# A change to a kernel

A Trainium2 kernel in raw Bass. Each change is traced through the code before it is run; then its result is given, and at the end why.

## The inputs

From the reference program:

~~~python
D_MODEL = 1024
BATCH = 1
SEQ = 512
DEPTH = 2
CONV_GROUPS = 8
CONV_GROUP_DIM = 64
CONV_DIM = CONV_GROUPS * CONV_GROUP_DIM
CONV_WIDTH = 3
GLA_HEADS = 4
GLA_DK = 64
GLA_DV = 128
GLA_RANK = 16
GLA_TAU = 16.0
GLA_CHUNK = 64
SWA_HEADS = 8
SWA_KV_HEADS = 2
SWA_HEAD_DIM = 64
SWA_WINDOW = 128
SWA_BLOCK = 128
ROPE_THETA = 500000.0
ROPE_DIM = SWA_HEAD_DIM // 4
N_BRANCHES = 3
BRANCH_WIDTH = 512
D_FF = 4 * D_MODEL
NORM_EPS = 1e-6
SPLITS = (CONV_DIM, CONV_DIM, CONV_DIM,
          GLA_HEADS * GLA_DK, GLA_HEADS * GLA_DK, GLA_HEADS * GLA_DV, GLA_HEADS * GLA_DV, GLA_RANK,
          SWA_HEADS * SWA_HEAD_DIM, SWA_KV_HEADS * SWA_HEAD_DIM, SWA_KV_HEADS * SWA_HEAD_DIM,
          N_BRANCHES * D_MODEL)
N_IN = sum(SPLITS)
kernel_name = "hybrid_conv_gla_swa_parallel_gated"
_drawn_inputs = setup_inputs
def setup_inputs(seed: int = 0) -> dict:
    key = jax.random.key(seed)
    ks = jax.random.split(key, 20)
    f32 = jnp.float32
    nrm = lambda k, shape, scale: jax.random.normal(k, shape, f32) * scale
    x = jax.random.normal(ks[0], (BATCH, SEQ, D_MODEL), f32)
    positions = jnp.broadcast_to(jnp.arange(SEQ, dtype=jnp.int32)[None, :], (BATCH, SEQ))
    return {
        "x": x,
        "positions": positions,
        "norm1_w": 1.0 + nrm(ks[1], (DEPTH, D_MODEL), 0.02),
        "w_in": nrm(ks[2], (DEPTH, D_MODEL, N_IN), D_MODEL ** -0.5),
        "conv_w": nrm(ks[3], (DEPTH, CONV_WIDTH, CONV_DIM), CONV_WIDTH ** -0.5),
        "conv_b": nrm(ks[4], (DEPTH, CONV_DIM), 0.02),
        "gla_wa2": nrm(ks[5], (DEPTH, GLA_RANK, GLA_HEADS * GLA_DK), GLA_RANK ** -0.5),
        "gla_ba": nrm(ks[6], (DEPTH, GLA_HEADS * GLA_DK), 0.1),
        "gla_onorm_w": 1.0 + nrm(ks[7], (DEPTH, GLA_DV), 0.02),
        "q_norm_w": 1.0 + nrm(ks[8], (DEPTH, SWA_HEAD_DIM), 0.02),
        "k_norm_w": 1.0 + nrm(ks[9], (DEPTH, SWA_HEAD_DIM), 0.02),
        "sinks": nrm(ks[10], (DEPTH, SWA_HEADS), 0.5),
        "w_branch": nrm(ks[11], (DEPTH, N_BRANCHES, BRANCH_WIDTH, D_MODEL), BRANCH_WIDTH ** -0.5),
        "w_o": nrm(ks[12], (DEPTH, D_MODEL, D_MODEL), D_MODEL ** -0.5),
        "norm2_w": 1.0 + nrm(ks[13], (DEPTH, D_MODEL), 0.02),
        "w_up": nrm(ks[14], (DEPTH, D_MODEL, D_FF), D_MODEL ** -0.5),
        "w_down": nrm(ks[15], (DEPTH, D_FF, D_MODEL), D_FF ** -0.5),
    }
def setup_inputs(seed=0):
    import zlib
    import numpy as np
    out = dict(_drawn_inputs(seed))
    spreads = {}
    factors = {'conv_b': 4.375,
     'gla_ba': 2.973,
     'gla_onorm_w': 6.801,
     'q_norm_w': 8.0,
     'k_norm_w': 8.0,
     'sinks': 56.848}
    for name, (base, spread) in spreads.items():
        noise = np.random.default_rng([zlib.crc32(name.encode()), seed]).standard_normal(out[name].shape)
        drawn = base * np.exp(spread * noise) if base else spread * noise
        out[name] = __import__('jax').numpy.asarray(drawn.astype(out[name].dtype))
    for name, factor in factors.items():
        out[name] = (out[name] * factor).astype(out[name].dtype)
    return out
~~~

## The kernel

This version passes the check below. Parts that the changes do not touch are left out, as marked.

~~~python
import concourse.bass as bass
from concourse import mybir
from contextlib import ExitStack
import numpy as np
D_MODEL, SEQ, DEPTH = 1024, 512, 2
P = 128
KT = D_MODEL // P
TT = SEQ // P
CONV_DIM, GLA_HEADS, GLA_DK, GLA_DV, GLA_RANK, GLA_CHUNK = 512, 4, 64, 128, 16, 64
SWA_HEADS, SWA_KV, SWA_DIM = 8, 2, 64
N_BRANCH, BRANCH_W, D_FF = 3, 512, 4096
BK = BRANCH_W // P
CHUNKS = SEQ // GLA_CHUNK
EPS = 1e-6
SIZES = dict(cx=CONV_DIM, cb=CONV_DIM, cc=CONV_DIM, gq=256, gk=256, gv=512, gr=512, ga=GLA_RANK,
             sq=512, sk=128, sv=128, gates=N_BRANCH * D_MODEL)
COL = {}
for _name, _n in SIZES.items():
    COL[_name] = sum(SIZES[x] for x in list(SIZES)[:len(COL)])
SLAB_COLS = 256
KVA_COLS = 256
QUARTERS = 4
SPLIT = 4
AHEAD = 3
FIRST = ("gq0", "gq1")
TOKEN_KINDS = ("kva", "sq", "gv", "gr", "wa", "wb", "db", "da")
PRODUCTS = 7
PRODUCT = (0, 4, 5, 2, 3, 1, 6)
PLACE = [PRODUCT.index(i) for i in range(PRODUCTS)]
PAIRS = 2
PROJ = ([f"gq{i}" for i in range(2)] + [f"gk{i}" for i in range(2)]
        + [f"{kind}{i}" for kind in ("kva", "sq", "gv", "gr", "cx", "cc", "cb") for i in range(4)])
GATES = [f"{kind}{8 * g + 4 * half + i}" for g in range(N_BRANCH) for half in range(2)
         for kind in ("gate", "br") for i in range(4)]
W_O = [f"{kind}{i}" for kind in ("wa", "wb") for i in range(4)]
MLP = [u for q in range(QUARTERS) for u in [f"up{8 * q + i}" for i in range(8)]
       + ([f"dn{14 * q + i}" for i in range(PRODUCTS * PAIRS)] if q < QUARTERS - 1 else
          [f"{half}{i}" for half in ("db", "da") for i in range(4)])]
LAYER = PROJ + GATES + W_O + MLP
UNIT = {u: i for i, u in enumerate(LAYER)}
UNITS = len(LAYER)
def step_of(word):
    return word.rstrip("0123456789"), int("0" + word[len(word.rstrip("0123456789")):])
def pieces_of(word):
    unit, _, some = word.partition(".")
    whole = range(TT) if step_of(unit)[0] in TOKEN_KINDS else range(2)
    return unit, [int(c) for c in some] if some else list(whole)
PE_ORDER = """gq0.0 gq1.0 UT0 UT1 gk0.0 UT2 UT3 gk1.0 gq0.1 gq1.1 NROW gk0.1 gk1.1 kva0 kva1 kva2 kva3 sq0.012 AT sq0.3 sq1.0 ZA
# ... lines 49 to 52 left out
ACT_ORDER = """+gk1 UT0 UT1 ss0 UT2 UT3 ss1 ss2 ss3 +kva0 +kva1 attz +kva2 +kva3 +sq0 +sq1 +sq2 kva0 kva1 kva2 kva3 +sq3 +gv0 ZA +gv1
# ... lines 54 to 57 left out
DVE_ORDER = """+gk1 UT0 UT1 UT2 UT3 RN +kva0 NROW gk0 +kva1 +kva2 gk1 +kva3 +sq0 +sq1 +sq2 kva0 kva1 kva2 kva3 +sq3 AT +gv0 ZA ZB
# ... lines 59 to 62 left out
PE_LATE = """wa0 wa1 wa2 wa3 wb0.01 V0 V1 V2 V3 wb0.23 wb1 wb2 wb3 up0.0 V4 V5 V6 V7 up1.0 up2.0 up3.0 up0.1 up1.1 up2.1 up3.1 up4
# ... lines 64 to 67 left out
ACT_LATE = """+wa3 +wb0 +wb1 +wb2 +wb3 V0 V1 V2 V3 +up0 +up1 +up2 sq0 sq1 +up3 sq2 V4 V5 V6 V7 sq3 +up4 rl0 hh0 +up5 rl1 +up6 rl2
# ... lines 69 to 75 left out
DVE_LATE = """+wa3 +wb0 +wb1 ra0 +wb2 ra1 ra2 ra3 +wb3 V0 V1 V2 V3 +up0 +up1 ta0 +up2 rb0 rb1 rb2 rb3 +up3 ta1 V4 V5 V6 V7 RM +up4
# ... lines 77 to 86 left out
SLAB = {}
# ... lines 88 to 95 left out
SLABS = len(set(SLAB.values()))
ACC_BANKS = {}
# ... lines 98 to 112 left out
ACC_USE, ACC_USES = {}, [0] * 4
# ... lines 114 to 117 left out
TILE_OF = {}
# ... lines 119 to 121 left out
TILES = sum(len(ACC_BANKS[k]) - 1 for k in TILE_OF)
FILL = {}
def add_fills(layer, words):
    for word in words:
        FILL[layer, word] = len(FILL)
add_fills(0, [f"UT{k}" for k in range(KT // 2, KT)])
for _l in range(DEPTH):
    for _word in PE_ORDER:
        _name = pieces_of(_word)[0]
        _kind, _i = step_of(_name)
        if _name in UNIT:
            continue
        if _kind in ("KV", "SC", "ZA", "ATT", "GO"):
            add_fills(_l, [f"{_word}a", f"{_word}b"])
# ... lines 136 to 142 left out
X_TILES = [(_t, _half) for _half in (1, 0) for _t in range(TT)]
X_RIGHT = TT
PC = dict(cw=0, cb=12, ba=16, on=18, qn=19, kn=19 + SWA_DIM, sink=19 + 2 * SWA_DIM)
N_PARAMS = 19 + 2 * SWA_DIM + SWA_HEADS
ROPE_HALF = SWA_DIM // 4 // 2
CC = dict(ident=0, invf=128, ones=136, scan=137, swam=649)
N_CONST = 905
HEADS_Q = SWA_HEADS + SWA_KV
PARAM_DMAS = 3
TWO_PI = 6.283185307179586
PI_1, PI_2 = 6.28125, 0.001934051513671875
PI_3 = TWO_PI - PI_1 - PI_2
ROUND = 1.5 * 2.0 ** 23
def hybrid_trunk(nc, x, positions, params, w_in, gla_wa2, w_branch, w_o, w_up, w_down, norms, consts, gmask, out):
    f32, f32r, i32 = mybir.dt.float32, mybir.dt.float32r, mybir.dt.int32
    ALU, ACT, AX = mybir.AluOpType, mybir.ActivationFunctionType, mybir.AxisListType
    ctx = ExitStack()
    with ctx:
        TILE = 2048
        BASE = -(-nc.sbuf_base // 64) * 64
        def at(name, tile, shape, dt=f32, extra=0):
            return nc.alloc_sbuf_tensor_at(name, [P] + shape, dt, offset=BASE + tile * TILE + extra)
# ... lines 165 to 176 left out
        S = at("gla_states", 48, [2, CHUNKS, P])
        gq = at("gla_q", 52, [2, SEQ])
        gk = at("gla_k", 54, [2, SEQ])
        gb = at("gla_b", 56, [2, SEQ])
# ... lines 181 to 187 left out
        mixed = at("mixed", 72, [KT, SEQ])
        vt = at("gla_v_tokens", 72, [TT, SEQ])
        attm = at("gla_att", 76, [GLA_HEADS, TT, P])
        sm = [at(f"probs{i}", 80 + 2 * i, [4, 2 * P]) for i in range(2)]
        gt = at("gate_tanh", 84, [4, SEQ])
# ... lines 193 to 199 left out
        T = [T3[:, i, :] for i in range(3)]
# ... lines 201 to 219 left out
        def after(name, shape, dt=f32):
            nonlocal o
            t = nc.alloc_sbuf_tensor_at(name, [P] + shape, dt, offset=BASE + o)
            o += -(-4 * int(np.prod(shape)) // 64) * 64
            return t
# ... lines 225 to 242 left out
        rsh = after("rsqrt_tokens_half", [TT])
        ssq = after("squares_qk", [TT, HEADS_Q])
        fq = after("factors_qk", [TT, HEADS_Q])
        sso = after("squares_o_sums", [TT, GLA_HEADS])
        fo = after("factors_o", [TT, GLA_HEADS])
        xss = after("squares_x_sums", [TT])
        rsq2 = after("rsqrt_tokens_mlp_sq", [TT])
        ident, ones = cst[:, 0:P], cst[:, CC["ones"]:CC["ones"] + 1]
        invf = cst[:, CC["invf"]:CC["invf"] + ROPE_HALF]
        scanm = cst[:, CC["scan"]:CC["scan"] + SEQ]
        swam = cst[:, CC["swam"]:CC["swam"] + 2 * P]
        neg4, d4, sum4, es4, den4 = ([small[:, 8 * i + 4 * j:8 * i + 4 * j + 4] for j in range(2)] for i in range(5))
        m4, one_col, zero_col = small[:, 40:44], small[:, 45:46], small[:, 46:47]
        acc = [ctx.enter_context(nc.psum_tensor(f"acc{i}", [P, SEQ], f32)) for i in range(4)]
        bank = [ctx.enter_context(nc.psum_tensor(f"bank{i}", [P, SEQ], f32)) for i in range(4)]
        def sem(name):
            return ctx.enter_context(nc.semaphore(name))
        in_full, masks_full, pos_full, gm_full, nw_full, par_full, out_full = map(
            sem, "in_full masks_full pos_full gm_full nw_full par_full out_full".split())
        x_full = [sem(f"x_full{i}") for i in range(TT)]
        x_right = [sem(f"x_right{i}") for i in range(TT)]
        raw_full = [sem(f"raw_full{i}") for i in range(2)]
        raw_free = [sem(f"raw_free{i}") for i in range(2)]
        down_full = [sem(f"down_full{i}") for i in range(PAIRS)]
        down_free = [sem(f"down_free{i}") for i in range(PAIRS)]
        acc_free = [sem(f"acc_free{i}") for i in range(4)]
        bank_free = [sem(f"bank_free{i}") for i in range(4)]
        (par_free, hi_done, lo_done, unit_done, tile_done, bank_full, ready0, rs_ready, a_ready, ga_ready,
         z_biased, softplus_ready, b_ready, gla_exps, gla_qk, kva_read, sq_sq, sq_summed, v_ready, gr_tanh, rg_ready,
         kendT_ready, att_ready, states_ready, yo_sq, yo_summed, ytok_ready, gla_hi, ygla_ready, q_roped, qT_ready,
         conv_val, conv_hi, yconv_ready, pv_hi, yswa_ready, scores_ready, exps_ready, den_ready,
         probs_ready, pprev_ready, pcur_ready, gate_scaled, gate_ready, mixed_done, mx_hi, mx_ready, x_upd,
         x_summed, u_hi, u_ready, hid_val, hid_hi, hid_ready, sums_val, sums_hi, sums_ready, diff_val, diff_hi,
         diff_ready, b12_summed, b11_summed, b21_summed, b22_summed, angle_ready, sines_ready, first_full, first_hi, first_lo) = map(sem, """
         par_free hi_done lo_done unit_done tile_done bank_full ready0 rs_ready a_ready ga_ready
         z_biased softplus_ready b_ready gla_exps gla_qk kva_read sq_sq sq_summed v_ready gr_tanh rg_ready
         kendT_ready att_ready states_ready yo_sq yo_summed ytok_ready gla_hi ygla_ready q_roped qT_ready
         conv_val conv_hi yconv_ready pv_hi yswa_ready scores_ready exps_ready den_ready
         probs_ready pprev_ready pcur_ready gate_scaled gate_ready mixed_done mx_hi mx_ready x_upd
         x_summed u_hi u_ready hid_val hid_hi hid_ready sums_val sums_hi sums_ready diff_val diff_hi
         diff_ready b12_summed b11_summed b21_summed b22_summed angle_ready sines_ready first_full first_hi first_lo""".split())
        UNIT_CREDIT = SPLIT
        def unit_at(l, u):
            return l * UNITS + UNIT[u]
        def ahead(l, u):
            n = unit_at(l, u) + AHEAD
            return (n // UNITS, LAYER[n % UNITS]) if n < DEPTH * UNITS else None
        def by_rows(u):
            kind, _ = step_of(u)
            return kind in TOKEN_KINDS or kind == "dn"
        def k_tiles(u):
            return BK if step_of(u)[0] == "br" else KT
        def slab_count(l, u):
            return (l * SLABS + SLAB[u]) // 2 + 1
        def slab_ends(u):
            kind, i = step_of(u)
            return i % 4 == 3 if kind == "br" else UNIT[u] % 2 == 1
        def down_block(i, pair):
            product, d = PRODUCT[i % PRODUCTS], down[pair]
            row, col = ((0, 0), (1, 0), (0, 0), (1, 1), (0, 1), (1, 1), (1, 0))[product]
            return d[:, :, row, col * SEQ:(col + 1) * SEQ]
        def raw_view(u):
            kind, i = step_of(u)
            if kind == "dn":
                return down_block(i // 2, i % 2)
            if kind in ("da", "db"):
                return down[i % 2][:, :, i // 2, SEQ * (kind == "db"):SEQ * (kind == "db") + SEQ]
            slot = SLAB[u] % 2
            if kind in TOKEN_KINDS:
                return (raw_kv if kind == "kva" else raw4)[slot][:, i % 2 * 2:i % 2 * 2 + 2, :]
            if kind == "br":
                return raw4[slot][:, :, i % 4 * P:i % 4 * P + P]
            return raw[slot][:, :, UNIT[u] % 2 * P:UNIT[u] % 2 * P + P]
        def split_view(high, u, l=0):
            if by_rows(u):
                w = (wh_rows if high else wl_rows)[unit_at(l, u) % SPLIT]
                return w[:, :, 0:KVA_COLS] if u.startswith("kva") else w[:]
            return (wh if high else wl)[unit_at(l, u) % SPLIT][:, 0:k_tiles(u), :]
        def split_ga(high, u, l=0):
            return (wh_rows if high else wl_rows)[unit_at(l, u) % SPLIT][:, :, KVA_COLS:KVA_COLS + GLA_RANK]
        def raw_ga_view(u):
            return raw_ga[:, UNIT[u] % 4 * 2:UNIT[u] % 4 * 2 + 2, :]
        def done(engine, l, u):
            engine.wait_ge(unit_done, unit_at(l, u) + 1 + UNIT_CREDIT)
            b = ACC_BANKS[u][0]
            return acc[b], acc_free[b]
        def tile_ready(engine, l, key, t):
            banks = ACC_BANKS[key]
            if t < len(banks) - 1:
                engine.wait_ge(tile_done, l * TILES + TILE_OF[key] + t + 1)
            elif len(banks) == TT:
                engine.wait_ge(unit_done, unit_at(l, key + "3") + 1 + UNIT_CREDIT)
            else:
                engine.wait_ge(unit_done, unit_at(l, f"dn{2 * int(key[1:]) + 1}") + 1 + UNIT_CREDIT)
            return acc[banks[t]], acc_free[banks[t]]
        def u_count(l, second, k):
            return (2 * l + second) * KT + (k if second else (k + KT // 2) % KT) + 1
        block = ctx.enter_context(nc.Block())
        @block.sync
        def _(sp):
            sp.dma_start(cst[:, 0:CC["scan"]], consts[:, 0:CC["scan"]]).then_inc(in_full, 16)
            def load(l, u, source, into=None):
                slot = SLAB[u] % 2
                sp.wait_ge(raw_free[slot], slab_count(l, u))
                sp.dma_start(raw[slot][:] if into is None else into, source).then_inc(raw_full[slot], 16)
            def rows(w, l, first, k, col, n):
                return w[l, first:first + k * P, col:col + n].rearrange("(k p) n -> p k n", p=P)
            def project(l, u):
                kind, i = step_of(u)
                slot = SLAB[u] % 2
                if kind == "kva":
                    load(l, u, rows(w_in, l, i * 2 * P, BK, COL["sk"], KVA_COLS), raw_kv[slot][:])
                elif kind in TOKEN_KINDS:
                    load(l, u, rows(w_in, l, i * 2 * P, BK, COL[kind], 2 * SLAB_COLS), raw4[slot][:])
                else:
                    load(l, u, rows(w_in, l, 0, KT, COL[kind] + i * P, SLAB_COLS))
            def x_half(half):
                cols = slice(half * SEQ, (half + 1) * SEQ)
                for t in range(TT):
                    sp.dma_start(x_tok[:, t, cols], x[0, t * P:(t + 1) * P, cols]).then_inc((x_full, x_right)[half][t], 16)
            x_half(1)
            sp.wait_ge(raw_free[0], 1)
            sp.dma_start(raw[0][:, KT // 2:, :], rows(w_in, 0, KT // 2 * P, KT // 2, COL["gq"], SLAB_COLS)).then_inc(first_full, 16)
            x_half(0)
            sp.dma_start(raw[0][:, 0:KT // 2, :], rows(w_in, 0, 0, KT // 2, COL["gq"], SLAB_COLS)).then_inc(raw_full[0], 16)
            for l in range(DEPTH):
                if l:
# ... lines 370 to 398 left out
            for n in range(2 * TT):
                t, half = X_TILES[n]
                sp.wait_ge(x_upd, 16 * (DEPTH - 1) + 8 + n + 1)
                cols = slice(half * SEQ, (half + 1) * SEQ)
                sp.dma_start(out[0, t * P:(t + 1) * P, cols], x_tok[:, t, cols]).then_inc(out_full, 16)
            sp.wait_ge(out_full, 16 * 2 * TT)
        @block.tensor
        def _(pe):
            pe.sem_inc(unit_done, UNIT_CREDIT)
            pe.wait_ge(ready0, 1)
            def open_bank(l, name):
                f = FILL[l, name]
                pe.wait_ge(bank_free[f % 4], f // 4 + 1)
                return bank[f % 4]
            def open_acc(l, key, t=0):
                b = ACC_BANKS[key][t]
                pe.wait_ge(acc_free[b], l * ACC_USES[b] + ACC_USE[key, b])
                return acc[b]
            def unit(l, u, right, pieces=(0, 1), ready=None, ready_at=None, gate=None, back=False):
                n, slot, a = k_tiles(u), unit_at(l, u) % SPLIT, acc[ACC_BANKS[u][0]]
                order = [(k + n // 2) % n if back else k for k in range(n)]
                if 0 in pieces:
                    if l == 0 and u in FIRST:
                        pe.wait_ge(first_lo, FIRST.index(u) + 1)
                    else:
                        pe.wait_ge(lo_done, unit_at(l, u) + 1)
                    open_acc(l, u)
                elif l == 0 and u in FIRST:
                    pe.wait_ge(lo_done, unit_at(l, u) + 1)
                if gate is not None:
                    gate()
                for at_k in range(n // 2 * pieces[0], n // 2 * (pieces[-1] + 1)):
# ... lines 431 to 433 left out
                    right_h, right_l = right(k)
                    nc.tensor.matmul(a[:], wh[slot][:, k, :], right_h, start=at_k == 0, stop=False)
                    nc.tensor.matmul(a[:], wh[slot][:, k, :], right_l, start=False, stop=False)
                    last = nc.tensor.matmul(a[:], wl[slot][:, k, :], right_h, start=False, stop=at_k == n - 1)
                if 1 in pieces:
                    last.then_inc(unit_done, 1)
            def token_unit(l, u, left_h, left_l, tiles=range(TT), ready=None, ready_at=None):
# ... lines 441 to 447 left out
                for t in tiles:
                    if part == 0:
                        open_acc(l, kind, t)
                    s = slice(t * P, (t + 1) * P)
                    for row in range(2):
                        k = 2 * part + row
                        to = acc[t][:, 0:cols]
                        nc.tensor.matmul(to, left_h[:, k, s], h[:, row, 0:cols], start=k == 0, stop=False)
                        nc.tensor.matmul(to, left_l[:, k, s], h[:, row, 0:cols], start=False, stop=False)
                        last = nc.tensor.matmul(to, left_h[:, k, s], lo[:, row, 0:cols], start=False, stop=k == KT - 1)
                    if part == 3 and t < TT - 1:
                        last.then_inc(tile_done, 1)
                if tiles[-1] == TT - 1:
                    last.then_inc(unit_done, 1)
            def product(l, u, tiles):
# ... lines 463 to 466 left out
                if tiles[0] == 0:
                    pe.wait_ge(lo_done, unit_at(l, u) + 1)
                    ready, first = ((hid_ready, 8 * n), (hid_ready, 8 * n + 4), (sums_ready, 4 * m), (sums_ready, 4 * m),
                                    (diff_ready, 4 * m), (sums_ready, 4 * m), (hid_ready, 8 * n + 4))[i]
                    pe.wait_ge(ready, first + 2 * pair + 2)
                for t in tiles:
                    if pair == 0:
                        open_acc(l, key, t)
                    to = acc[ACC_BANKS[key][t]]
                    for row in range(2):
                        k = 2 * pair + row
                        s = slice(t * P, (t + 1) * P)
                        s22 = slice(2 * P + t * P, 2 * P + (t + 1) * P)
                        left = [(h11[z][:, k, s], h2[z][:, k, s], hs[z][:, k, 1, s], hs[z][:, k, 0, s], hd[z][:, k, s],
                                 hs[z][:, k, 2, s], h2[z][:, k, s22])[i] for z in range(2)]
                        nc.tensor.matmul(to[:], left[0], h[:, row, :], start=k == 0, stop=False)
                        nc.tensor.matmul(to[:], left[1], h[:, row, :], start=False, stop=False)
                        last = nc.tensor.matmul(to[:], left[0], lo[:, row, :], start=False, stop=k == BK - 1)
                    if t == 1:
                        last.then_inc(unit_done, 1)
                    elif pair == 1:
                        last.then_inc(tile_done, 1)
            def u_tile(k):
                return uh[:, k, :], ul[:, k, :]
            def transposed_x(l, name, ready, count):
                b = open_bank(l, name)
                pe.wait_ge(ready, count)
                k = step_of(name)[1]
                for t in range(TT):
                    last = nc.tensor.transpose(b[:, t * P:(t + 1) * P], x_tok[:, t, k * P:(k + 1) * P], ident)
                last.then_inc(bank_full, 1)
            def rows(l, name, ready, source):
                b = open_bank(l, name)
                pe.wait_ge(ready, l + 1)
                for t in range(TT):
                    last = nc.tensor.transpose(b[:, t * P:(t + 1) * P], source[:, t:t + 1].broadcast_to([P, P]), ident)
                last.then_inc(bank_full, 1)
            pe.wait_ge(in_full, 16)
# ... lines 505 to 508 left out
            for l in range(DEPTH):
                for step in PE_ORDER:
                    word, pieces = pieces_of(step)
                    kind, i = step_of(word)
                    if kind in ("gq", "gk"):
                        unit(l, word, u_tile, pieces, u_ready, lambda k: u_count(l, 0, k), back=True)
                    elif kind in TOKEN_KINDS:
# ... lines 516 to 527 left out
                    elif kind == "AT":
                        b = open_bank(l, word)
                        pe.wait_ge(a_ready, l + 1)
                        for t in range(TT):
                            last = nc.tensor.transpose(b[0:GLA_RANK, t * P:(t + 1) * P], a_tok[:, t, :], ident)
                        last.then_inc(bank_full, 1)
                    elif kind == "ZA":
                        for pair in range(2):
                            b = open_bank(l, word + "ab"[pair])
                            pe.wait_ge(ga_ready, l + 1)
                            nc.tensor.matmul(b[:], wa2[:, pair * P:(pair + 1) * P], gaT[0:GLA_RANK, :],
                                             start=True, stop=True).then_inc(bank_full, 1)
                    elif kind in ("KD", "QT"):
# ... lines 541 to 543 left out
                        for t in range(TT):
                            last = nc.tensor.transpose(b[:, t * P:(t + 1) * P],
                                                       qt[:, t, slot:slot + 2, :].rearrange("p h d -> p (h d)"), ident)
                        last.then_inc(bank_full, 1)
                    elif kind == "KT":
                        b = open_bank(l, word)
                        pe.wait_ge(gla_qk, l * 2 + i + 1)
                        for t in range(TT):
                            last = nc.tensor.transpose(b[:, t * P:(t + 1) * P], gk[:, i, t * P:(t + 1) * P], ident)
                        last.then_inc(bank_full, 1)
                    elif kind == "ATT":
                        both = [open_bank(l, word + half) for half in "ab"]
                        pe.wait_ge(gla_qk, l * 2 + i + 1)
                        for t in range(TT):
                            for odd, c in ((0, 0), (1, 1), (0, 1), (1, 0)):
                                r, q = GLA_DK * odd, GLA_CHUNK * c
                                s = slice(t * P + q, t * P + q + GLA_CHUNK)
                                last = nc.tensor.matmul(both[odd][q:q + GLA_CHUNK, s], kin[r:r + GLA_DK, i, s],
                                                        gq[r:r + GLA_DK, i, s], start=True, stop=True)
                                if t == TT - 1 and odd != c:
                                    last.then_inc(bank_full, 1)
                    elif kind == "KV":
                        both = [open_bank(l, word + half) for half in "ab"]
                        pe.wait_ge(kendT_ready, l * 2 + i + 1)
                        pe.wait_ge(v_ready, l * 4 + 4)
                        for t in (3, 0, 1, 2):
                            for odd, h in ((0, 0), (1, 1), (0, 1), (1, 0)):
                                if t == TT - 1 and odd:
                                    continue
                                r = GLA_CHUNK * odd
                                last = nc.tensor.matmul(
                                    both[odd][GLA_DK * h:GLA_DK * (h + 1), t * P:(t + 1) * P],
                                    kendT[r:r + GLA_CHUNK, i, t, GLA_DK * h:GLA_DK * (h + 1)],
                                    vt[r:r + GLA_CHUNK, t, (2 * i + h) * P:(2 * i + h + 1) * P], start=True, stop=True)
                                if t == 2 and odd != h:
                                    last.then_inc(bank_full, 1)
                    elif kind == "GO":
                        both = [open_bank(l, word + half) for half in "ab"]
                        pe.wait_ge(att_ready, l * 4 + 4)
                        pe.wait_ge(states_ready, l * 2 + 2)
                        for t in (2 * i, 2 * i + 1):
                            for pair in range(2):
                                at_o = slice((t % 2 * 2 + pair) * P, (t % 2 * 2 + pair + 1) * P)
                                for odd in range(2):
                                    h = 2 * pair + odd
                                    nc.tensor.matmul(both[odd][:, at_o], attm[:, h, t, :], vt[:, t, h * P:(h + 1) * P],
                                                     start=t % 2 + pair == 0, stop=False)
                        for c in range(4 * i, 4 * i + 4):
                            to = slice(GLA_CHUNK * (c % 2), GLA_CHUNK * (c % 2 + 1))
                            for pair in range(2 if c else 0):
                                at_o = slice((c // 2 % 2 * 2 + pair) * P, (c // 2 % 2 * 2 + pair + 1) * P)
                                for odd in range(2):
                                    r = GLA_DK * odd
                                    last = nc.tensor.matmul(both[odd][to, at_o],
                                                            gq[r:r + GLA_DK, pair, c * GLA_CHUNK:(c + 1) * GLA_CHUNK],
                                                            S[r:r + GLA_DK, pair, c - 1, :], start=False,
                                                            stop=c % 4 >= 2 and pair == 1)
                                    if c % 4 == 3 and pair == 1:
                                        last.then_inc(bank_full, 1)
                    elif kind == "YT":
                        b = open_bank(l, word)
                        pe.wait_ge(ytok_ready, l * 2 + 2)
                        for t in range(TT):
                            last = nc.tensor.transpose(b[:, t * P:(t + 1) * P], yo[t // 2][:, t % 2, i, :], ident)
                        last.then_inc(bank_full, 1)
                    elif kind == "SC":
                        half, n = i // TT, i % TT
                        pe.wait_ge(qT_ready, l * 5 + 3 + 2 * half)
                        both = [open_bank(l, word + part) for part in "ab"]
                        first = 0 if n else P
                        for j in range(2):
                            for odd in range(2):
                                r = SWA_DIM * odd
                                last = nc.tensor.matmul(
                                    both[odd][:, j * 2 * P + first:(j + 1) * 2 * P],
                                    sq[r:r + SWA_DIM, 2 * half + j, n * P:(n + 1) * P],
                                    kd[r:r + SWA_DIM, (n - 1) * P + first:(n + 1) * P], start=True, stop=True)
                                if j == 1:
                                    last.then_inc(bank_full, 1)
                    elif kind == "PT":
                        pe.wait_ge(probs_ready, l * 8 + i + 1)
                        for cur in ((0, 1) if i % TT else (1,)):
                            b = open_bank(l, word + ("cur" if cur else "prev"))
                            for h in range(4):
                                last = nc.tensor.transpose(b[:, h * P:(h + 1) * P], sm[i % 2][:, h, cur * P:(cur + 1) * P], ident)
                            last.then_inc(bank_full, 1)
                    elif kind == "PV":
                        half, n = i // TT, i % TT
                        b = open_bank(l, word)
                        def weighted(kv, cur):
                            r = SWA_DIM * kv
                            return nc.tensor.matmul(b[r:r + SWA_DIM, 2 * kv * P:(2 * kv + 2) * P], vd[:, n - 1 + cur, kv, :],
                                                    pT[:, cur, 2 * kv:2 * kv + 2, :].rearrange("p h c -> p (h c)"),
                                                    start=cur == 0 or n == 0, stop=cur == 1)
# ... lines 638 to 651 left out
                            def branches_ready():
                                pe.wait_ge(yconv_ready, l * 4 + 4)
                                pe.wait_ge(ygla_ready, l * 4 + 4)
                                pe.wait_ge(yswa_ready, l * 8 + 8)
                            def y_tile(k):
                                return yh[:, g * BK + k, :], yl[:, g * BK + k, :]
# ... lines 658 to 676 left out
        def _(act):
# ... lines 678 to 680 left out
            def filled(l, name):
                f = FILL[l, name]
                act.wait_ge(bank_full, f + 1)
                return bank[f % 4], bank_free[f % 4]
            def split_high(l, u):
                if u.startswith("dn"):
# ... lines 687 to 690 left out
                    else:
                        act.wait_ge({2: b11_summed, 3: b22_summed, 4: b12_summed, 6: b21_summed}[i],
                                    2 * (l * (QUARTERS - 1) + q) + pair + 1)
                elif u[0] == "d":
# ... lines 695 to 702 left out
            def split_ahead(l, u):
                if ahead(l, u):
                    split_high(*ahead(l, u))
            def norm_high(l, name, second):
                b, _ = filled(l, name)
                k = step_of(name)[1]
                col = (l + DEPTH * second) * KT + k
                nc.scalar.activation(uh[:, k, :], b[:], ACT.Copy, scale=nw[:, col:col + 1]).then_inc(u_hi, 1)
            def square_sum(t):
                nc.scalar.activation(junk[:], x_tok[:, t, :], ACT.Square,
                                     accum_out=xss[:, t:t + 1]).then_inc(x_summed, 1)
                nc.scalar.drain()
            act.wait_ge(ready0, 1)
            act.wait_ge(angle_ready, 1)
            nc.scalar.activation(sin8[:], angle[:, 0], ACT.Sin)
            nc.scalar.activation(angle[:, 2], angle[:, 0], ACT.Sin, scale=0.5).then_inc(sines_ready, 1)
            act.wait_ge(nw_full, 16)
            act.wait_ge(first_full, 16)
            nc.scalar.activation(split_view(True, "gq0")[:, KT // 2:], raw_view("gq0")[:, KT // 2:], ACT.Copy).then_inc(first_hi, 1)
            for k in range(KT // 2, KT):
                norm_high(0, f"UT{k}", 0)
            nc.scalar.activation(split_view(True, "gq1")[:, KT // 2:], raw_view("gq1")[:, KT // 2:], ACT.Copy).then_inc(first_hi, 1)
            act.wait_ge(raw_full[0], 16)
            for u in FIRST:
                nc.scalar.activation(split_view(True, u)[:, 0:KT // 2], raw_view(u)[:, 0:KT // 2], ACT.Copy).then_inc(hi_done, 1)
            split_high(0, "gk0")
            for l in range(DEPTH):
                for word in ACT_ORDER:
# ... lines 731 to 743 left out
                    elif kind == "kva":
                        act.wait_ge(rs_ready, l + 1)
                        a, _ = tile_ready(act, l, "kva", i)
                        for kv in range(SWA_KV):
                            part = slice(kv * SWA_DIM, (kv + 1) * SWA_DIM)
                            nc.scalar.activation(sqr[:, 0, i * P:(i + 1) * P][:, part], a[:, part], ACT.Square,
                                                 accum_out=ssq[:, i, SWA_HEADS + kv:SWA_HEADS + kv + 1])
# ... lines 751 to 757 left out
                    elif kind == "gv":
                        a, free = tile_ready(act, l, "gv", i)
                        nc.scalar.activation(vt[:, i, :], a[:], ACT.Copy, scale=rst[:, i:i + 1]).then_inc(free, 1)
                        nc.scalar.drain().then_inc(v_ready, 1)
                    elif kind == "gr":
# ... lines 763 to 889 left out
        def _(dve):
            V = nc.vector
# ... lines 892 to 896 left out
            def filled(l, name):
                f = FILL[l, name]
                dve.wait_ge(bank_full, f + 1)
                return bank[f % 4], bank_free[f % 4]
            def split_low(l, u):
                dve.wait_ge(hi_done, unit_at(l, u) + 1)
                if u.startswith("kva"):
                    V.tensor_tensor(split_ga(False, u, l), raw_ga_view(u), split_ga(True, u, l).bitcast(f32), ALU.subtract)
                V.tensor_tensor(split_view(False, u, l), raw_view(u), split_view(True, u, l).bitcast(f32),
                                ALU.subtract).then_inc(lo_done, 1)
                if not u.startswith("d") and slab_ends(u):
                    V.drain().then_inc(raw_free[SLAB[u] % 2], 1)
            def split_ahead(l, u):
                if ahead(l, u):
                    split_low(*ahead(l, u))
            def norm_low(l, name, second):
                k = step_of(name)[1]
                col = (l + DEPTH * second) * KT + k
                b, free = filled(l, name)
                dve.wait_ge(u_hi, u_count(l, second, k))
                V.scalar_tensor_tensor(out=ul[:, k, :], in0=b[:], scalar=nw[:, col:col + 1], in1=uh[:, k, :].bitcast(f32),
                                       op0=ALU.mult, op1=ALU.subtract).then_inc(free, 1)
                V.drain().then_inc(u_ready, 1)
            def scaled_q(l, i):
                a, free = done(dve, l, f"gq{i}")
                V.scalar_tensor_tensor(out=gq[:, i, :], in0=a[:], scalar=GLA_DK ** -0.5, in1=rs[:],
                                       op0=ALU.mult, op1=ALU.mult).then_inc(free, 1)
            def scaled_gate(l, i):
                a, free = done(dve, l, f"gate{i}")
                V.tensor_tensor(gt[:, i % 4, :], a[:], rs[:], ALU.mult).then_inc(free, 1)
                V.drain().then_inc(gate_scaled, 1)
            def conv_low(l, i):
                dve.wait_ge(conv_hi, l * 4 + i + 1)
                V.tensor_tensor(yl[:, i, :], conv[i % 2][:], yh[:, i, :].bitcast(f32), ALU.subtract).then_inc(yconv_ready, 1)
            def inverse_root(mean, y, scratch, bits):
                V.tensor_scalar(bits, mean.bitcast(i32), 1, None, ALU.logical_shift_right)
                V.drain()
                V.tensor_scalar(y.bitcast(i32), bits, -1, 0x5F3759DF, ALU.mult, ALU.add)
                V.drain()
                for _ in range(3):
                    V.tensor_tensor(scratch, mean, y, ALU.mult)
                    V.drain()
                    V.scalar_tensor_tensor(out=scratch, in0=scratch, scalar=-0.5, in1=y, op0=ALU.mult, op1=ALU.mult)
                    V.drain()
                    V.scalar_tensor_tensor(out=y, in0=scratch, scalar=1.5, in1=y, op0=ALU.add, op1=ALU.mult)
                    V.drain()
            def row_norm(n, y):
                dve.wait_ge(x_summed, (n + 1) * TT)
                V.tensor_scalar(stat[:, 0, 0:TT], xss[:], 1.0 / D_MODEL, EPS, ALU.mult, ALU.add)
                V.drain()
                inverse_root(stat[:, 0, 0:TT], y, stat[:, 2, 0:TT], stat_i[:, 0:TT])
# ... lines 948 to 958 left out
            for part in (PI_1, PI_2, PI_3):
                V.scalar_tensor_tensor(out=angle[:, 0], in0=angle[:, 1], scalar=-part, in1=angle[:, 0],
                                       op0=ALU.mult, op1=ALU.add)
                V.drain()
            V.tensor_scalar(angle[:, 0], angle[:, 0], 3.1415925, -3.1415925, ALU.min, ALU.max).then_inc(angle_ready, 1)
            dve.wait_ge(sines_ready, 1)
            V.tensor_tensor(angle[:, 1], angle[:, 2], angle[:, 2], ALU.mult)
            V.tensor_scalar(nsin8[:], sin8[:], -1.0, None, ALU.mult)
# ... lines 967 to 970 left out
            def first_low(u, high_done, low_done, k):
                dve.wait_ge(high_done, FIRST.index(u) + 1)
                V.tensor_tensor(split_view(False, u)[:, k], raw_view(u)[:, k], split_view(True, u)[:, k].bitcast(f32),
                                ALU.subtract).then_inc(low_done, 1)
# ... lines 975 to 982 left out
            for l in range(DEPTH):
# ... lines 984 to 1098 left out
                        def heads(table, n):
                            return table[:].unsqueeze(2).broadcast_to([P, TT, HEADS_Q, n])
# ... lines 1101 to 1154 left out
                        V.scalar_tensor_tensor(out=yl[:, 4 + i, :], in0=b[:], scalar=par[:, PC["on"]:PC["on"] + 1],
                                               in1=yh[:, 4 + i, :].bitcast(f32), op0=ALU.mult, op1=ALU.subtract).then_inc(free, 1)
# ... lines 1157 to 1193 left out
                def mixed_low(d):
                    dve.wait_ge(mx_hi, l * 8 + d + 1)
                    V.scalar_tensor_tensor(out=yl[:, d, :], in0=mixed[:, d, :], scalar=0.5, in1=yh[:, d, :].bitcast(f32),
                                           op0=ALU.mult, op1=ALU.subtract).then_inc(mx_ready, 1)
# ... lines 1198 to 1226 left out
                def scaled_into_x(row, t, half, part):
                    x_at = x_tok[:, 2 * row + t, half * SEQ:(half + 1) * SEQ]
                    return V.scalar_tensor_tensor(out=x_at, in0=part, scalar=rsq2[:, 2 * row + t:2 * row + t + 1], in1=x_at,
                                                  op0=ALU.mult, op1=ALU.add)
                def down_sums(q, place, t):
                    i = PRODUCT[place]
                    a, free = tile_ready(dve, l, f"p{PRODUCTS * q + place}", t)
                    if i in (1, 5, 6):
                        row, half = {1: (0, 0), 5: (0, 1), 6: (1, 0)}[i]
                        scaled_into_x(row, t, half, a[:]).then_inc(free, 1)
                        return
                    g = gsum[{0: 0, 2: 1, 3: 2, 4: 3}[i]][:, t, :]
                    if q == 0:
                        V.tensor_copy(g, a[:]).then_inc(free, 1)
                    else:
                        V.tensor_tensor(g, g, a[:], ALU.add).then_inc(free, 1)
                def fold(i):
                    g1, g6, g5, g7 = (g[:] for g in gsum)
                    if i == 1:
                        V.tensor_tensor(g6, g6, g1, ALU.add)
                    elif i == 3:
                        V.tensor_tensor(g7, g7, g6, ALU.add)
                    else:
                        row, half, part = {0: (0, 0, g1), 2: (0, 1, g6), 4: (1, 1, g7), 5: (1, 0, g7),
                                           6: (0, 1, g5), 7: (1, 1, g5)}[i]
                        for t in range(2):
                            scaled_into_x(row, t, half, part[:, t, :])
                for word in DVE_LATE:
# ... lines 1255 to 1294 left out
                    elif kind == "dl":
                        dve.wait_ge(diff_hi, l * (QUARTERS - 1) + i + 1)
                        V.tensor_tensor(hd[1][:], hd_sum[:], hd[0][:].bitcast(f32), ALU.subtract).then_inc(diff_ready, 4)
                    elif kind == "su":
                        k = i % BK
# ... lines 1300 to 1311 left out
                    elif kind in ("ta", "tb", "tc", "td"):
# ... lines 1313 to 1315 left out
                        if kind == "ta":
                            dve.wait_ge(down_full[pair], (n + 1) * 32)
                            V.tensor_tensor(b12, b22, b12, ALU.subtract).then_inc(b12_summed, 1)
                        elif kind == "tb":
                            V.tensor_tensor(b11, b12, b11, ALU.add).then_inc(b11_summed, 1)
                        elif kind == "tc":
                            V.tensor_tensor(b21, b21, b11, ALU.subtract).then_inc(b21_summed, 1)
                        else:
                            V.tensor_tensor(b22, b22, b11, ALU.subtract).then_inc(b22_summed, 1)
                    elif kind == "fo":
                        fold(i)
# ... lines 1327 to 1346 left out
def kernel(**inputs):
# ... lines 1348 to 1350 left out
    def cols(w):
        return w.reshape(DEPTH, -1, P).transpose(0, 2, 1)
# ... lines 1353 to 1360 left out
        np.broadcast_to(sinks, (DEPTH, P, SWA_HEADS))], axis=2)
# ... lines 1362 to 1368 left out
    for name, value in feed.items():
        value = np.ascontiguousarray(value)
        arrays[f"in_{name}_dram"] = value
        args.append(nc.dram_tensor(f"in_{name}_dram", value.shape, mybir.dt.from_np(value.dtype), kind="ExternalInput").ap())
    args.append(nc.dram_tensor("out_0_dram", (1, SEQ, D_MODEL), mybir.dt.float32, kind="ExternalOutput").ap())
# ... lines 1374 to 1377 left out
~~~

## The check

Each version is built for the chip and then run in the instruction-level simulator with its race detector on. The run must end, and the outputs must be finite and agree with the reference within bounds. A version can fail by a data race, a semaphore race, a deadlock, NaN or inf, wrong values, a read of memory that it has not written, or a refusal by the build. The simulator fills memory that was never written with NaN and refuses most reads of bytes that still belong to an earlier tile. The race detector takes semaphore waits and drains, with what follows from them, as order. Queue order serves between TensorE's matmuls and transposes, except in the row-tile case below; on another engine it does not order a compute instruction's write after an earlier compute instruction's read, whatever the distance. It also counts as data races, when nothing orders them, two engines on one PSUM bank and 32-partition quadrant, reads included; two matmuls from different row tiles of one tiling mode into one bank and quadrant; and two Pool instructions in which different Q7 cores both read or both write the same 16 partitions, the cores being counted from each operand's start partition. A wait on an engine's compute instruction covers its earlier compute instructions. Most reads of SBUF or PSUM bytes last written under another tensor's name are refused, padding included.

## Change 1, to the kernel above

~~~diff
--- before.py
+++ after.py
@@ -273,14 +273,14 @@
          conv_val, conv_hi, yconv_ready, pv_hi, yswa_ready, scores_ready, exps_ready, den_ready,
          probs_ready, pprev_ready, pcur_ready, gate_scaled, gate_ready, mixed_done, mx_hi, mx_ready, x_upd,
          x_summed, u_hi, u_ready, hid_val, hid_hi, hid_ready, sums_val, sums_hi, sums_ready, diff_val, diff_hi,
-         diff_ready, b12_summed, b11_summed, b21_summed, b22_summed, angle_ready, sines_ready, first_full, first_hi, first_lo) = map(sem, """
+         diff_ready, b12_summed, b11_summed, b21_summed, b22_summed, angle_ready, sines_ready, first_full, first_hi, first_lo, own_chunks_done) = map(sem, """
          par_free hi_done lo_done unit_done tile_done bank_full ready0 rs_ready a_ready ga_ready
          z_biased softplus_ready b_ready gla_exps gla_qk kva_read sq_sq sq_summed v_ready gr_tanh rg_ready
          kendT_ready att_ready states_ready yo_sq yo_summed ytok_ready gla_hi ygla_ready q_roped qT_ready
          conv_val conv_hi yconv_ready pv_hi yswa_ready scores_ready exps_ready den_ready
          probs_ready pprev_ready pcur_ready gate_scaled gate_ready mixed_done mx_hi mx_ready x_upd
          x_summed u_hi u_ready hid_val hid_hi hid_ready sums_val sums_hi sums_ready diff_val diff_hi
-         diff_ready b12_summed b11_summed b21_summed b22_summed angle_ready sines_ready first_full first_hi first_lo""".split())
+         diff_ready b12_summed b11_summed b21_summed b22_summed angle_ready sines_ready first_full first_hi first_lo own_chunks_done""".split())
         UNIT_CREDIT = SPLIT
         def unit_at(l, u):
             return l * UNITS + UNIT[u]
@@ -586,19 +586,26 @@
                                 at_o = slice((t % 2 * 2 + pair) * P, (t % 2 * 2 + pair + 1) * P)
                                 for odd in range(2):
                                     h = 2 * pair + odd
-                                    nc.tensor.matmul(both[odd][:, at_o], attm[:, h, t, :], vt[:, t, h * P:(h + 1) * P],
-                                                     start=t % 2 + pair == 0, stop=False)
-                        for c in range(4 * i, 4 * i + 4):
-                            to = slice(GLA_CHUNK * (c % 2), GLA_CHUNK * (c % 2 + 1))
-                            for pair in range(2 if c else 0):
-                                at_o = slice((c // 2 % 2 * 2 + pair) * P, (c // 2 % 2 * 2 + pair + 1) * P)
-                                for odd in range(2):
+                                    for c in range(2):
+                                        own = slice(GLA_CHUNK * c, GLA_CHUNK * (c + 1))
+                                        last = nc.tensor.matmul(both[odd][own, at_o], attm[own, h, t, own],
+                                                                vt[own, t, h * P:(h + 1) * P],
+                                                                start=t % 2 + pair == 0, stop=False)
+                        last.then_inc(own_chunks_done, 1)
+                        pe.wait_ge(own_chunks_done, l * 2 + i + 1)
+                        for t in (2 * i, 2 * i + 1):
+                            for pair in range(2):
+                                at_o = slice((t % 2 * 2 + pair) * P, (t % 2 * 2 + pair + 1) * P)
+                                for odd, c in ((0, 1), (1, 0), (0, 0), (1, 1)):
+                                    if t == 0 and c == 0:
+                                        continue
                                     r = GLA_DK * odd
-                                    last = nc.tensor.matmul(both[odd][to, at_o],
-                                                            gq[r:r + GLA_DK, pair, c * GLA_CHUNK:(c + 1) * GLA_CHUNK],
-                                                            S[r:r + GLA_DK, pair, c - 1, :], start=False,
-                                                            stop=c % 4 >= 2 and pair == 1)
-                                    if c % 4 == 3 and pair == 1:
+                                    n = 2 * t + c
+                                    last = nc.tensor.matmul(both[odd][GLA_CHUNK * c:GLA_CHUNK * (c + 1), at_o],
+                                                            gq[r:r + GLA_DK, pair, n * GLA_CHUNK:(n + 1) * GLA_CHUNK],
+                                                            S[r:r + GLA_DK, pair, n - 1, :], start=False,
+                                                            stop=t % 2 == 1 and pair == 1)
+                                    if t % 2 == 1 and pair == 1 and odd == c:
                                         last.then_inc(bank_full, 1)
                     elif kind == "YT":
                         b = open_bank(l, word)
~~~

### Trace

1. The diff in order.
 - Hunk 1 adds one semaphore, `own_chunks_done`, at the end of both the tuple and the name string.
 - Hunk 2a, step "GO": each attention-times-value matmul, previously K=128 and M=128, becomes two with K=64 and M=64. They read `attm[own, h, t, own]` and `vt[own, t, ...]` and write `both[odd][own, at_o]`.
 - Hunk 2b: the last of them increments `own_chunks_done`, and PE waits for `l * 2 + i + 1`.
 - Hunk 2c: the state matmuls loop over t, pair and (odd, c). Chunk index is n = 2t+c, skipped at n = 0, and the `bank_full` condition is new.

2. Semaphore naming. Both lists end with the new name after `first_lo`, so `map(sem, ...)` unpacks one more value on each side and no earlier name shifts. The semaphores total roughly 120 against the 256 on the core, of which some are reserved. This closes.

3. Are the contents of the smaller matmuls the same sum? ATT writes `both[odd][q:q + GLA_CHUNK, s]`, with keys of chunk c on partitions q..q+63 and queries of the same chunk in columns s. Only the diagonal blocks are products. `attm` is therefore keys on partitions and queries along the last axis. The line that fills its off-diagonal blocks is left out. The old K=128 sum is right only if those blocks are zero, and the new code does not read them. For c=1, lhsT is `attm[64:128, h, t, 64:128]`, rhs is `vt[64:128, t, h*128:(h+1)*128]`, and the output is partitions 64..127 by 128 columns. Query rows match output partitions. Contraction start partitions match on both operands (0/0 or 64/64). Placements (0,0) and (64,64) at K=M=64 are ones that ATT and KV also use. The operands are legal SBUF reads and a PSUM write, and 128 columns stay inside one bank.

4. Written bits. The flag is `start=t % 2 + pair == 0`. For i=0: t=0, pair=0, odd=0, c=0 starts, clearing bank `both[0]` on quadrants 0 and 1; c=1 then starts as well. Would the second start erase the bits of the first, so that a later state matmul overwrites instead of adding? The Trainium skill's PSUM page gives the zero region as the 2 KiB bank times the quadrants written, so c=1 clears quadrants 2 and 3 only. Then pair=1 (columns 128..255), t=1 pair=0 (256..383) and t=1 pair=1 (384..511) use start=False. Their bits are clear and they overwrite. For i=1, t=2 and 3 have t%2 of 0 and 1, giving the same pattern. Every one of the 512 columns in all four quadrants is written before the state phase adds, and no start occurs in that phase.

5. Row tiles inside the first phase. `both[0]` receives row tile 0 on quadrants 0-1 and row tile 64 on quadrants 2-3; `both[1]` likewise. Two row tiles never meet in one bank and quadrant, since output partition and row tile are both 64c. No conflict here.

6. Row tiles between phases. The state matmuls use row tile 64*odd. In `both[0]`, c=1 comes from row tile 0 onto quadrants 2-3, which row tile 64 wrote in the first phase. In `both[1]`, c=0 comes from row tile 64 onto quadrants 0-1, which row tile 0 wrote. Queue order does not serve across row tiles of one tiling mode in one bank and quadrant, so an order is needed. At the end of the loops `last` is the matmul t=2i+1, pair=1, odd=1, c=1, the sixteenth of the sixteen. `last.then_inc(own_chunks_done, 1)` sits on the matmul itself, not on a nop, and the wait precedes all state matmuls. Does it cover the other fifteen, among them those of row tile 0? The check says a wait on an engine's compute instruction covers its earlier compute instructions, and the TensorE page of the Trainium skill says concurrent tiles' MATMULs complete in program order. Covered.

7. Values of that wait. Each GO step increments once: l=0 i=0 gives 1, i=1 gives 2; l=1 i=0 gives 3, i=1 gives 4. The wait asks for exactly 1, 2, 3, 4, provided GO0 precedes GO1 within the layer. The `PE_ORDER` part containing them is left out, but two halves in index order fit the `FILL` names. Even with the reverse order the value would have to be judged from unseen text, so nothing is concluded there. PE is the only incrementer and nothing clears the semaphore. The incrementing matmul precedes the wait on the queue and depends on nothing later, so there is no cycle.

8. Row tiles within the state phase. Bank `both[odd]` only ever sees row tile 64*odd, for c=0 and c=1 alike. The order (0,1), (1,0), (0,0), (1,1) alternates banks, and same-bank matmuls share a row tile, so queue order serves them.

9. State indices.
 - First trip, i=0, t=0: c=0 is skipped, as the old `range(2 if c else 0)` did; c=1 gives n=1, gq columns 64..127, S index 0, output 64..127.
 - Middle, i=0, t=1, c=0: n=2, gq 128..191, S index 1, output 0..63, columns (2+pair)*128.
 - Last, i=1, t=3, c=1: n=7, gq 448..511, S index 6.

 The old formula used c//2%2, which equals t%2, so columns agree. The stop flag `t % 2 == 1 and pair == 1` equals `c % 4 >= 2 and pair == 1`.

10. `bank_full`. Increments need t%2==1, pair==1, odd==c. They are the third matmul, (0,0), and the fourth, (1,1), of the final group: two per GO step, as before, for fills a then b. When the first fires, `both[0]` has had (0,1) and (0,0), so bank a is complete. Could a reader of bank a meet a PE write? Only (1,1) remains, and it writes `both[1]`. When the second fires, everything is done. No instruction carries two increments, because the `own_chunks_done` one is on a different matmul.

11. Later overwriters of attm, vt, gq and S. All first-phase reads precede both `bank_full` increments, and after the first only one state matmul is outstanding, as before. The waits `att_ready`, `states_ready` and both `open_bank` calls remain ahead of the new reads. `v_ready` for `vt` is waited for at KV.

12. Python names. `n` is now set in the GO branch. The SC and PV branches assign their own `n` before `weighted` uses it, while `unit` has its own local. `to` is gone from this branch, and the printed uses elsewhere are local to their functions.

13. Weighing. No fault was found. The riskiest access is the state matmul (odd=0, c=1) adding from row tile 0 onto quadrants 2-3 of `both[0]`, written just before from row tile 64. `pe.wait_ge(own_chunks_done, l * 2 + i + 1)` closes it, and the double start is closed by the quadrant-wise zero region. The remaining doubt is the unprinted order of GO0 and GO1. The forecast is a pass.

Verdict before the run: it passes the check (chance of passing: 91 in 100).

### Result

The version passed the check.

## Why change 1 passed

A near version failed with a data race:

~~~text
PsumBankConflict: PSUM bank conflict (core 0): PE WRITE(bank3) and the earlier PE WRITE(bank3) both use PSUM bank 7, partitions 64-95, and nothing orders them: the earlier instruction is PE instruction #642 and engine PE is only synchronized with PE instructions through #618. PSUM collision: two Tensor Engine matmuls from different row tiles (stationary operands at SBUF partitions 64 and 0, tiling mode 64x64) write the same PSUM bank quadrant (partitions 64-127 and 64-127) without ordering. The PE array runs different row tiles of one tiling mode concurrently; on trn2 this is NRT error 1004 (PSUM_COLLISION) at 4 or more fp32 columns per matmul and silently wrong sums at 1-2 columns.
[cut]
~~~

From that version to this one (the hunks that bear on the fault; 2 others are left out):

~~~diff
--- before.py
+++ after.py
@@ -589,7 +589,12 @@
                                     for c in range(2):
                                         own = slice(GLA_CHUNK * c, GLA_CHUNK * (c + 1))
-                                        nc.tensor.matmul(both[odd][own, at_o], attm[own, h, t, own],
-                                                         vt[own, t, h * P:(h + 1) * P],
-                                                         start=t % 2 + pair == 0, stop=False)
+                                        last = nc.tensor.matmul(both[odd][own, at_o], attm[own, h, t, own],
+                                                                vt[own, t, h * P:(h + 1) * P],
+                                                                start=t % 2 + pair == 0, stop=False)
+                        last.then_inc(own_chunks_done, 1)
+                        pe.wait_ge(own_chunks_done, l * 2 + i + 1)
+                        for t in (2 * i, 2 * i + 1):
+                            for pair in range(2):
+                                at_o = slice((t % 2 * 2 + pair) * P, (t % 2 * 2 + pair + 1) * P)
                                 for odd, c in ((0, 1), (1, 0), (0, 0), (1, 1)):
                                     if t == 0 and c == 0:
~~~

The riskiest place is the state matmul of `both[0]` with `odd, c` = 0, 1. It contracts over partitions 0-63 (`r = GLA_DK * odd`) and adds into output partitions 64-127, which the `own` matmul with c = 1 has just written from partitions 64-127. `both[1]` has the mirror case on partitions 0-63. The check's rule is that queue order does not serve TensorE writes from different row tiles of one tiling mode into one bank and quadrant, and the Trainium skill's PSUM page says software must order them. `last.then_inc(own_chunks_done, 1)` sits on the sixteenth own-chunk matmul, and `pe.wait_ge(own_chunks_done, l * 2 + i + 1)` stands before every state matmul.

The near version had neither line, and ran both kinds inside one `t`, `pair` iteration. Its message names row tiles 64 and 0 in mode 64x64, both on partitions 64-127 of `bank3`, with PE synchronized only through #618 and the earlier write at #642. The pair is likely an own c = 1 matmul and an odd = 0, c = 1 state matmul. In the kernel before the change, the K=128 attention matmul did not share the states' 64x64 tiling mode, the condition the message names.

Within each phase, a bank and quadrant sees one row tile. The start flags are safe because clearing is per written quadrant.

On a chip. No chip run of this version is shown, and a pass in the simulator leaves that open.

The trace in hindsight. The forecast was right. Step 6 decided it: it found both cross-row-tile pairs and closed them with the increment on the sixteenth matmul and the wait. Step 2 is false where it says "roughly 120": the printed declarations give 31 outside the long tuple and 70 in it, 101 in all, still below the 256 on the core, of which some are reserved. Step 7 left the order of GO0 and GO1 open because that part of `PE_ORDER` is left out; the pass shows the wait values are met in that order. Step 3 left the zeros of the off-diagonal `attm` blocks to left-out lines, and the new matmuls do not read them.

To carry over. When a K=128 matmul is split into 64-row tiles that share a PSUM accumulation with other 64-row matmuls, list the row tile of every write per bank and quadrant. Wherever it changes within one tiling mode, look for a semaphore wait that covers the earlier matmul, or an explicit drain, since queue order does not serve there.
